# A change to a kernel

A Trainium2 kernel in Tile. Each change is traced through the code before it is run; then its result is given, and at the end why.

## The inputs

From the reference program:

~~~python
D_MODEL = 1024
BATCH = 1
SEQ = 512
DEPTH = 2
N_MIXERS = 3
POOL_WINDOWS = (2, 4, 8, 16)
POOL_GROUPS = len(POOL_WINDOWS)
POOL_GROUP_DIM = D_MODEL // POOL_GROUPS
SGU_CHUNK = 128
SGU_WIDTH = D_MODEL
SGU_HEAD_DIM = 128
SGU_HEADS = SGU_WIDTH // SGU_HEAD_DIM
MLA_HEADS = 16
MLA_Q_LORA = 256
MLA_KV_LORA = 128
MLA_NOPE = 128
MLA_ROPE = 64
MLA_V = 128
ROPE_THETA = 10000.0
Q_BLOCK = 128
D_FF = 4 * D_MODEL
RMS_EPS = 1e-6
LN_EPS = 1e-5
MAX_POS_OFFSET = 4096
N_POOL_LAYERS = len(range(0, DEPTH, N_MIXERS))
N_SGU_LAYERS = len(range(1, DEPTH, N_MIXERS))
N_MLA_LAYERS = len(range(2, DEPTH, N_MIXERS))
kernel_name = 'hybrid_pool_sgu_mla_decoder'
~~~

The reference program's inputs, by name, type and shape:

~~~text
x: float32 [1, 512, 1024]
c: float32 [1, 1024]
positions: int32 [1, 512]
ada_w: float32 [2, 1024, 6144]
ada_b: float32 [2, 6144]
norm_mix_g: float32 [2, 1024]
norm_mlp_g: float32 [2, 1024]
pool_w: float32 [1, 4, 256, 256]
pool_scale: float32 [1, 1024]
sgu_w_in: float32 [1, 1024, 2048]
sgu_ln_g: float32 [1, 1024]
sgu_ln_b: float32 [1, 1024]
sgu_w_s: float32 [1, 8, 128, 128]
sgu_b_s: float32 [1, 8, 128]
sgu_w_out: float32 [1, 1024, 1024]
mla_w_dq_dkv: float32 [0, 1024, 448]
mla_q_norm_g: float32 [0, 256]
mla_kv_norm_g: float32 [0, 128]
mla_w_uq: float32 [0, 256, 3072]
mla_w_ukv: float32 [0, 128, 4096]
mla_w_o: float32 [0, 2048, 1024]
mlp_w1: float32 [2, 1024, 4096]
mlp_w2: float32 [2, 4096, 1024]
final_g: float32 [1024]
~~~

## The kernel

This version passes the check below. Parts that the changes do not touch are left out, as marked.

~~~python
from contextlib import ExitStack
import concourse.bass as bass
import concourse.tile as tile
from concourse import mybir
from concourse._compat import with_exitstack
F32 = mybir.dt.float32
F32R = mybir.dt.float32r
AF = mybir.ActivationFunctionType
ALU = mybir.AluOpType
PSUM = bass.MemoryType.PSUM
PE = mybir.EngineType.PE
P = 128
D = 1024
S = 512
KD = D // P
NT = S // P
HEADS = 8
RMS_EPS = 1e-6
LN_EPS = 1e-5
SWEEP = 7
# ... lines 21 to 26 stand in the diff
    return 24 * n + 2 * k
def c_sh(n, k):
    return 24 * n + 2 * k + 1
def c_g(n, k):
    return 24 * n + 16 + k
LOADS = """
    x m20 ag2 m22 m21 m23 gt11 pw2 gt10 m12 m10 m13 m11 m33 ag0 m01 pw1 m02 m00 m03 m32 m30 ag3 pw0 m31
    n11 pw3 raw0 n00 n21 n01 raw1
"""
# ... lines 36 to 42 left out
GM = [0, 2, 3]
GT = [1]
BUSY = {"rowc": 10, "gm2": 7, "win2": 3, "gm3": 2, "rb": 2, "sweep": 4}
EARLY = 2
@with_exitstack
def decoder_kernel(ctx: ExitStack, tc: tile.TileContext, xtok, vecs, rows, fgrow, ada0, adag, ada1, pool_w, w1s, w1f, w1b, w2, w_v, w_u, w_o, wsT, lnp, bs, out):
    nc = tc.nc
    V, A, G, T = nc.vector, nc.scalar, nc.gpsimd, nc.tensor
    ctx.enter_context(tc.manual_schedule(engines={PE}))
    big = ctx.enter_context(tc.tile_pool(name="big", bufs=1))
    w4 = ctx.enter_context(tc.tile_pool(name="w4", bufs=3))
    wts = ctx.enter_context(tc.tile_pool(name="wts", bufs=5))
    cp = ctx.enter_context(tc.tile_pool(name="cp", bufs=1))
    sm = ctx.enter_context(tc.tile_pool(name="sm", bufs=3))
    ps = ctx.enter_context(tc.tile_pool(name="ps", bufs=4, space=PSUM))
    xz = ctx.enter_context(tc.tile_pool(name="xz", bufs=4, space=PSUM))
    ALL = slice(None)
    tok = [slice(P * t, P * t + P) for t in range(NT)]
    def shift(pool, words):
        if words % LINE:
            pool.tile([P, words % LINE], F32, name="shift", tag=f"shift{len(shifts)}", bufs=1)
            shifts.append(words)
# ... lines 65 to 67 left out
    def bank(name, pool=None):
        pool = pool or ps
        return pool.tile([P, S], F32, name=name, tag="mm" if pool is ps else "xz")
# ... lines 71 to 75 left out
    G.memset(mhalf, -0.5)
    ident = cp.tile([P, P], F32, name="ident")
    G.memset(ident, 0.0)
    G.affine_select(out=ident, in_=ident, compare_op=ALU.not_equal, fill=1.0, base=0, pattern=[[-1, P]], channel_multiplier=1)
# ... lines 80 to 82 left out
    def slot(tag, shape, name, dt=F32):
        pool = big if tag in ("P0", "P1", "P2", "P3", "R0", "R1", "R2", "S6", "S7") else late[0]
        return pool.tile(shape, dt, name=name, tag=tag)
    def hparts(tags):
        return [slot(t, [P, 2, 2, S], "hb", F32R) for t in tags]
    h_ = hparts(["P0", "P1", "P2", "P3"])
    x_ = [slot(f"R{h}", [P, 2, D], f"x{h}") for h in range(2)]
    slot("R2", [P, 8, 256], "pad")
    h32 = [slot(f"S{6 + j}", [P, 4, S], "h32") for j in range(2)]
    cb = big.tile([P, D], F32, name="cb", tag="cb")
    gb = big.tile([P, D], F32, name="gb", tag="gb")
    shift(big, 16)
    def X(t):
        return x_[t // 2][:, t % 2]
    def H(k, c):
        return h_[k // 2][:, 0, k % 2, c], h_[k // 2][:, 1, k % 2, c]
    def H2(k, c):
        return h_[k // 2][:, 0, :, c], h_[k // 2][:, 1, :, c]
# ... lines 101 to 108 stand in the diff
        return wts.tile([P, D], dt, name=tag, tag=tag)
    def wpair():
        return wtile("wh"), wtile("wl")
    def split(r, n=1):
        h, l = wpair()
        for q in range(n):
            c = slice(D // n * q, D // n * (q + 1))
            A.activation(h[:, c], r[:, c], AF.Copy)
            V.tensor_tensor(l[:, c], r[:, c], f32(h[:, c]), ALU.subtract)
        return h, l
    def cut(hl_, *ix):
        return hl_[0][ix], hl_[1][ix]
    def mm3(o, w, m, first, last, two={}, **kw):
        (wh, wl), (mh, ml) = w, m
        for q, (a, b) in enumerate(((wl, mh), (wh, ml), (wh, mh))):
            at = two.get(q)
            for c in (slice(0, at), slice(at, None)) if at else (ALL,):
                T.matmul(o[:, c], a, b[:, c], start=first and q == 0 and not c.start, stop=last and q == 2 and c.stop is None, **kw)
    def finish_mods(i, b, pm):
        V.tensor_tensor(mods[i][:, 2 * b : 2 * b + 2], pm, vec[:, V_ADAB + 48 * i + 2 * b : V_ADAB + 48 * i + 2 * b + 2], ALU.add)
        n, q = divmod(b, 12)
        if q < 8:
            g0 = (V_MIX, V_MLP)[n] + 8 * i + q
            V.scalar_tensor_tensor(scl[i][n][:, q : q + 1], mod(i, 2 * b), 1.0, vec[:, g0 : g0 + 1], ALU.add, ALU.mult)
    pmv = {}
    def ada_tile(i, t, src, get):
        r = get()
        nc.sync.dma_start(r, src)
        b, j = divmod(t, 2)
        if j == 0:
            pmv[i, b] = sm.tile([P, 2], F32, name="pmv", tag="pmv")
        V.scalar_tensor_tensor(r, r, 1.0, cb, ALU.mult, ALU.mult, accum_out=pmv[i, b][:, j : j + 1])
        if j == 1:
            finish_mods(i, b, pmv.pop((i, b)))
    def get4():
        return w4.tile([P, D], F32, name="ada", tag="w4")
    def ada_pair(i, b, src, tag):
        r = slot(tag, [P, 2, D], "ada")
        nc.sync.dma_start(r, src.rearrange("q p c -> p q c"))
        pm = sm.tile([P, 2], F32, name="pmv", tag="pmv")
        for j in range(2):
            V.scalar_tensor_tensor(r[:, j], r[:, j], 1.0, cb, ALU.mult, ALU.mult, accum_out=pm[:, j : j + 1])
        finish_mods(i, b, pm)
    dram = ctx.enter_context(tc.tile_pool(name="dram", bufs=1, space=bass.MemoryType.DRAM))
    def spread_cols(cols, name):
        po = bank("pb")[0:KD, 0:P]
        T.transpose(po, cols, ident)
        r = sm.tile([KD, P], F32, name="line", tag="line", bufs=1)
        A.activation(r, po, AF.Copy)
        line = dram.tile([KD, P], F32, name=name)
        G.dma_start(line, r)
        G.dma_start(gb, line.rearrange("(o k) p -> o (k p)", o=1).to_broadcast([P, D]))
    xd = {}
    def spill(h):
        xd[h] = dram.tile([P, 2, D], F32, name=f"xd{h}")
        G.dma_start(xd[h], x_[h])
    def reload(h, tag):
        x_[h] = slot(tag, [P, 2, D], f"x{h}")
        nc.sync.dma_start(x_[h], xd[h])
    def power(v, n):
        r = sm.tile([P, n], F32, name="rr", tag=f"rr{n}")
        G.tensor_tensor(r, v, mhalf[:, 0:n], ALU.pow)
        return r
    def rsqrt(src, mul, eps, n):
        v = sm.tile([P, n], F32, name="rv", tag=f"rv{n}")
        V.tensor_scalar(v, src, mul, eps, ALU.mult, ALU.add)
        return power(v, n)
    with (
        tc.tile_pool(name="st", bufs=1) as st,
        tc.tile_pool(name="st2", bufs=2) as st2,
        tc.manual_schedule(engines={mybir.EngineType.DVE, mybir.EngineType.Activation, mybir.EngineType.SP}),
    ):
# ... lines 181 to 185 left out
        for g in range(4):
            G.memset(band[:, :, g], 1.0 / (2 << g))
        m = band.rearrange("p n g w -> p (n g) w")
        G.affine_select(out=m, in_=m, compare_op=ALU.is_ge, fill=0.0, base=0, pattern=[[0, 8], [1, W]], channel_multiplier=-1)
        for g in range(4):
            m = band[:, :, g]
            G.affine_select(out=m, in_=m, compare_op=ALU.is_ge, fill=0.0, base=(2 << g) - 1, pattern=[[0, 2], [-1, W]], channel_multiplier=1)
# ... lines 193 to 195 left out
        def edges():
            for g in range(4):
                win = 2 << g
                m = band[:, 0, g, : win - 1]
                V.scalar_tensor_tensor(m, edge[:, : win - 1], float(win), m, ALU.mult, ALU.mult)
            m = band.rearrange("p n g w -> p (n g) w")[:, :, 0:P]
            V.tensor_tensor(m, m, ident.unsqueeze(1).to_broadcast([P, 8, P]), ALU.subtract)
        ss = cp.tile([P, NT], F32, name="ss")
        sqs = {e: st.tile([P, D], F32, name=f"sq{j}") for j, e in enumerate((V, A))}
        def squares(out, t, c, on):
            j = sqs[on][:, 0 : c.stop - c.start]
            if on is A:
                A.activation(j, X(t)[:, c], AF.Square, scale=D**-0.5, accum_out=out)
            else:
                V.scalar_tensor_tensor(j, X(t)[:, c], 1.0 / D, X(t)[:, c], ALU.mult, ALU.mult, accum_out=out)
        ca = st.tile([P, KD], F32, name="ca")
        A.activation(ca, vec[:, V_C : V_C + KD], AF.Silu)
        cab = st.tile([P, KD, P], F32, name="cab")
        psb = st.tile([P, D], F32, name="psb")
        def busy(name, o, what=None):
            what = cab.rearrange("p k c -> p (k c)") if what is None else what
            n = min(256, what.shape[-1])
            for _ in range(BUSY.get(name, 0)):
                T.matmul(o[:, 0:n], ones, what[:, 0:n], start=True, stop=True)
        def spread_row(o, r, f):
            for n in range(2):
                pc = bank("pc")
                if (r, n) == (0, 0):
                    busy("rowc", pc, ones)
                T.matmul(pc, ones[32 * r : 32 * r + 1, :], row[32 * r : 32 * r + 1, S * n : S * n + S], start=True, stop=True)
# ... lines 226 to 236 left out
        tiles, taken, nslot = {}, {tag: [] for tag in ("w4", "wh", "wl")}, [0]
        queue = LOADS.split()
        pw = st.tile([P, KD, 256], F32, name="pw")
        def places(name):
            kind = name.rstrip("0123456789")
# ... lines 242 to 244 left out
        def load(name):
            kind, d = name.rstrip("0123456789"), [int(c) for c in name if c.isdigit()]
            for j, (pool, tag) in enumerate(places(name)):
                r = pool.tile([P, D], F32, name="ada", tag=tag) if pool is w4 else wtile(tag, F32)
                src = {"ag": lambda g: adag[GM.index(g), j], "m": lambda g, q: ada0[4 * g + q], "gt": lambda g, q: ada0[32 + 2 * GT.index(g) + q], "n": lambda k, q: ada0[16 + 2 * k + q]}[kind]
# ... lines 250 to 287 left out
        def gm(g):
            po = pgs[g] = bank("pg", xz)[:, 0:256]
# ... lines 290 to 312 left out
        def windows(g):
            for k in (2 * g, 2 * g + 1):
                po = pqs[k] = bank("pq")
# ... lines 316 to 324 left out
        def product(g):
            for h in range(2):
                po = pos[g, h] = bank("po", xz).rearrange("p (t c) -> p t c", t=2)
# ... lines 328 to 334 left out
        def add(g, h):
            c = slice(256 * g, 256 * g + 256)
            V.tensor_tensor(x_[h][:, :, c], x_[h][:, :, c], pos.pop((g, h)), ALU.add)
# ... lines 338 to 347 left out
        def turned(g):
            for k in (2 * g, 2 * g + 1):
                A.activation(xf(k), pxs.pop(k), AF.Copy)
# ... lines 351 to 356 left out
        def n_fin(k):
            for q in range(2):
                c, b = c_sc(1, k) + q, V_ADAB + c_sc(1, k) + q
                A.activation(mod(0, c), pm2[k][:, q : q + 1], AF.Identity, bias=vec[:, b : b + 1])
            g = vec[:, V_MLP + k : V_MLP + k + 1]
            A.activation(scl[0][1][:, k : k + 1], mod(0, c_sc(1, k)), AF.Identity, scale=g, bias=g)
        def sweep_load(k):
            r = st2.tile([P, D], F32, name="raw", tag="raw")
            nc.sync.dma_start(r[:, 0 : P * SWEEP], w1s[k])
            wk[k] = [r[:, 0 : P * SWEEP]]
        def sweep_hi(k):
            wk[k] += [t[:, 0 : P * SWEEP] for t in wpair()]
            A.activation(wk[k][1], wk[k][0], AF.Copy)
        def sweep_lo(k):
            V.tensor_tensor(wk[k][2], wk[k][0], f32(wk[k][1]), ALU.subtract)
# ... lines 372 to 374 left out
        def sum3():
            V.tensor_reduce(s3, ssg[:, :, 0:3], mybir.AxisListType.X, ALU.add)
            V.tensor_scalar(s3, s3, RMS_EPS, None, ALU.add)
        def tot():
            V.tensor_tensor(s3, s3, ssg[:, :, 3], ALU.add)
            rt.append(power(s3, NT))
        def spread_norms():
            rbs.append(bank("rb", xz))
            busy("rb", rbs[0])
            for t in range(NT):
                r = rt[1][:, t : t + 1]
                if t % 2:
                    V.tensor_scalar(diag[:, t], ident, r, None, ALU.mult)
                else:
                    A.activation(diag[:, t], ident, AF.Copy, scale=r)
                T.matmul(rbs[0][:, tok[t]], ones, diag[:, t], start=True, stop=True)
        def norm_hi(k):
            t = xf(k)
            V.scalar_tensor_tensor(t, t, scl[0][1][:, k : k + 1], rbs[0], ALU.mult, ALU.mult)
            A.activation(H(k, ALL)[0], t, AF.Identity, bias=mod(0, c_sh(1, k)))
        def norm_lo(k):
            h, l = H(k, ALL)
            V.scalar_tensor_tensor(l, xf(k), mod(0, c_sh(1, k)), f32(h), ALU.add, ALU.subtract)
        def norm_out(k):
            A.activation(xf(k), xf(k), AF.Identity, bias=mod(0, c_sh(1, k)))
        work = dict(
            rowc=lambda: spread_row(cb, 0, AF.Silu),
            rowp=lambda: spread_row(psb, 2, AF.Copy),
            cab=lambda: V.tensor_copy(cab, ca.unsqueeze(2).to_broadcast([P, KD, P])),
            sq=lambda t, on=A: squares(ss[:, t : t + 1], t, slice(0, D), on),
            sm=sums_of, rms=rms, edge=edges, bandr=bands, m=m, n=n_, nf=n_fin, fin=fin, gm=gm, gt=gt, gc=gc, bc=bc, we=we,
            win=windows, pd=pooled, pr=product, ad=add, tn=turn, td=turned, s=lambda _: sum3(), tot=tot,
# ... lines 407 to 409 left out
        for op in WORK.split():
            on_v, op = op.endswith("V"), op.rstrip("V")
            kind, d = op.rstrip("0123456789"), [int(c) for c in op if c.isdigit()]
            work[kind](*d, *([V] if on_v else []))
            loads()
        sweep = [bank("po", xz) for _ in range(SWEEP - 4)] + [bank("po") for _ in range(4)]
        busy("sweep", sweep[0])
        for k in range(KD):
            norm_hi(k)
            if k + 1 < KD:
                queue += [n for n in (f"n{k + 1}0", f"raw{k + 1}", f"n{k + 1}1") if n not in LOADS]
# ... lines 421 to 435 left out
            (xh, xl), (wh, wl) = H(k, ALL), wk[k][1:]
            fs = [slice(P * f, P * f + P) for f in range(SWEEP)]
            for f in range(EARLY):
                T.matmul(sweep[f], wl[:, fs[f]], xh, start=(k == 0), stop=False)
                T.matmul(sweep[f], wh[:, fs[f]], xh, start=False, stop=False)
            for f in range(EARLY):
                T.matmul(sweep[f], wh[:, fs[f]], xl, start=False, stop=(k == KD - 1))
            for f in range(EARLY, SWEEP):
                mm3(sweep[f], ((wh[:, fs[f]], wl[:, fs[f]])), (xh, xl), k == 0, k == KD - 1)
    late.append(ctx.enter_context(tc.tile_pool(name="late", bufs=1)))
    shift(late[0], PAD)
    ORDER = (1, 5, 6, 3, 7, 2, 4)
    IN_X = (1, 6, 7, 4)
    CHAIN = {5: (0, 1), 6: (1, 1), 4: (1, 0)}
    TAKES = {1: (0, 0), 2: (0, 0), 6: (0, 1), 3: (0, 1), 5: (1, 1), 7: (1, 1), 4: (1, 0)}
    first, half = slice(0, 256), slice(256, 512)
    def minus(o, p, q):
        V.tensor_tensor(o, p, q, ALU.subtract)
    def parts(o, a):
        A.activation(o[0], a, AF.Copy)
        V.tensor_tensor(o[1], a, f32(o[0]), ALU.subtract)
    class Sums:
        def __init__(self):
            self.of = {1: lambda k: H(k, first), 2: lambda k: H(4 + k, first), 4: lambda k: H(4 + k, half), 7: lambda k: H(k, half)}
        def step(self, n):
            def a(r, j):
                return h32[j][:, :, 256 * r : 256 * r + 256]
            def operand(m, tag):
                t = slot(tag, [P, 2, 4, 256], "as", F32R)
                self.of[m] = lambda k: (t[:, 0, k], t[:, 1, k])
                return t[:, 0], t[:, 1]
            if n == 0:
                minus(a(1, 1), a(1, 0), a(1, 1))
                parts(operand(5, "R2"), a(1, 1))
            elif n == 1:
                minus(a(1, 1), a(1, 1), a(0, 0))
                parts(operand(6, "R0"), a(1, 1))
            elif n == 2:
                minus(a(0, 0), a(0, 0), a(1, 0))
                V.tensor_tensor(a(1, 1), a(1, 1), a(0, 1), ALU.add)
                parts(operand(3, "R1"), a(1, 1))
# ... lines 477 to 483 stand in the diff
        TS = ["T0", "T2", "T1", "R2"]
        gs, ys, asums = {}, {}, Sums()
        def G_(c, r, j):
            at = c // 2, r, j
            if at not in gs:
                gs[at] = slot(GS[4 * at[0] + 2 * r + j], [P, 2, 4, 256], "g")
            return gs[at][:, c % 2]
        def y(t, dh):
            if t // 2 not in ys:
                ys[t // 2] = slot(YS[t // 2], [P, 2, D], "y")
            return ys[t // 2][:, t % 2, S * dh : S * dh + S]
        def square(t):
            A.activation(t, t, AF.Square)
# ... lines 497 to 504 stand in the diff
            return split(raw4(w1f[u - SWEEP]))
        def f_run(u, w):
            po = bank("po")
            wv = w[0].rearrange("p (k c) -> p k c", k=KD), w[1].rearrange("p (k c) -> p k c", k=KD)
# ... lines 509 to 524 stand in the diff
            c, j, m = u
            def b(r, n):
                return blk(c, j, r, n)
            def add(o, r, n):
                G.dma_start(o, w1b[i, 2 * c + j, r, n], accum_op=ALU.add)
            t = b(0, 0)
            if m in (5, 6):
                V.tensor_tensor(t, t, b(*CHAIN[m]), ALU.add)
            if m == 5:
                add(b(0, 1), 1, 1)
            wb = b(1, 1) if m == 3 else b(1, 0) if m == 2 else b(0, 1) if m == 7 else t
            w = split(wb)
            if m == 6:
                add(t, *CHAIN[4])
            for at in more.get(u, ()):
                blk(*at)
            return w
        XS, ZS = {}, {}
        def s_run(u, w):
            c, j, m = u
# ... lines 545 to 551 stand in the diff
                for k in range(4):
# ... lines 553 to 581 stand in the diff
                return G_(c, r, j)
            a = {1: q(0, 0), 5: q(1, 0), 6: q(1, 0), 3: q(0, 0), 7: q(1, 0), 2: q(0, 1), 4: q(1, 1)}[m]
            if m == 5:
                minus(a, a, q(1, 1))
            elif m == 6:
                minus(a, a, q(0, 0))
            elif m == 3:
                V.tensor_tensor(a, q(0, 1), q(1, 0), ALU.add)
            elif m == 7:
                V.scalar_tensor_tensor(a, a, -1.0, q(1, 1), ALU.mult, ALU.subtract)
            o = slot(f"R{c % 2}", [P, 2, 4, 2, P], "o", F32R)
            parts((o[:, 0].rearrange("p a h t -> p a (h t)"), o[:, 1].rearrange("p a h t -> p a (h t)")), a)
            if m == 1 and c not in ts:
# ... lines 595 to 610 stand in the diff
        XB, ZB = {}, {}
        def p_run(u, ready):
            c, m = u
            o, w = ready
            banks = XB if m in IN_X else ZB
            start, stop = c == 0 and m in (1, 5, 2), c == 3 and m in (4, 3, 2)
            if start:
                for hf in range(2):
                    banks[hf] = bank("pm", ps if m == 2 else xz)
            end = m == 4 and c == 3
            for n in range(8):
                p, hf = (n % 4, n // 4) if end else (n // 2, n % 2)
                wv = cut(w[p // 2], ALL, slice(S * (p % 2), S * (p % 2) + S))
                if (end and i and hf):
                    continue
                mm3(banks[hf], cut(o, ALL, p, hf), wv, start and p == 0, stop and p == 3, skip_group_check=True)
                if end and p == 3 and hf == 0:
                    final(2, 0, 0, S, banks[0], None)
            if end:
                if i == 0:
                    final(3, 0, 0, S, banks[1], None)
                else:
                    for n in range(2):
                        cs = slice(256 * n, 256 * n + 256)
                        for p in range(4):
                            wv = cut(w[p // 2], ALL, slice(S * (p % 2) + cs.start, S * (p % 2) + cs.stop))
                            mm3(banks[1][:, cs], cut(o, ALL, p, 1), wv, False, p == 3, skip_group_check=True)
                        final(3, 0, cs.start, 256, banks[1][:, cs], None)
                return
            if c < 3:
                return
            r, dh = TAKES[m]
            for hf in range(2):
# ... lines 644 to 678 stand in the diff
                continue
            if kind == "x":
                u()
                continue
            x = real.index(n)
            s = 0
            for m in real[x:]:
                s += items[units[m][0]]
                if s > 5 and m != n:
# ... lines 688 to 697 stand in the diff
        tmp = sm.tile([P, S], F32, name="tmp", tag="tmp")[:, 0:n]
        xt = X(t)[:, c0 : c0 + n]
        if y is not None:
            V.tensor_tensor(y, y, src, ALU.add)
        V.tensor_tensor(tmp, src if y is None else y, gb[:, c0 : c0 + n], ALU.mult)
        V.tensor_tensor(xt, xt, tmp, ALU.add)
        if t not in sums:
            sums[t] = sm.tile([P, 4], F32, name="sums", tag=f"sums{t}", bufs=1), []
        s, cs = sums[t]
        A.activation(tmp, xt, AF.Square, scale=D**-0.5, accum_out=s[:, len(cs) : len(cs) + 1])
        cs.append(c0)
        if len(cs) == 2:
            V.tensor_scalar(s[:, 3:4], s[:, 0:1], s[:, 1:2], RMS_EPS, ALU.add, ALU.add)
        elif len(cs) == 3:
            V.tensor_tensor(s[:, 3:4], s[:, 3:4], s[:, 2:3], ALU.add)
    def rms(t):
        return power(sums.pop(t)[0][:, 3:4], 1)
    def normed(hf, i, n):
        xs = []
        x2 = slot(f"R{hf}", [P, 2, D], "xs") if n else None
        for r in range(2):
            t = x2[:, r] if n else w4.tile([P, D], F32, name="xs", tag="w4")
            A.activation(t, X(2 * hf + r), AF.Copy, scale=rms(2 * hf + r))
            xs.append(t)
        c = slice(256 * hf, 256 * hf + 256)
        if (i, n, hf) == (1, 0, 0):
            h_[:] = hparts(["S0", "S1", "S2", "S3"])
        if (i, n, hf) == (1, 1, 0):
            h32[:] = [slot(f"P{j}", [P, 4, S], "h32") for j in range(2)]
            h_[:] = hparts(["S0", "S1", "S2", "S3"])
        for k in range(0, KD, 2):
            px = bank("px")
            for q in range(2):
                for r in range(2):
                    T.transpose(px[:, 256 * q + P * r : 256 * q + P * r + P], xs[r][:, P * (k + q) : P * (k + q) + P], ident)
            tt = h32[k // 4][:, k % 4 : k % 4 + 2, c] if i and n else sm.tile([P, 2, 256], F32, name="tt", tag="tmp")
            for q in range(2):
                a, b = scl[i][n][:, k + q : k + q + 1], mod(i, c_sh(n, k + q))
                if q:
# ... lines 737 to 748 stand in the diff
    def spread(i, name):
        return lambda: spread_cols(mods[i][:, c_g(1, 0) : c_g(1, 0) + KD], name)
# ... lines 751 to 781 stand in the diff
        for hf in range(2):
            ts = (2 * hf, 2 * hf + 1)
            pos = {t: bank("po", xz) for t in ts}
            for k in range(KD):
                for t in ts:
                    mm3(pos[t], H(k, tok[t]), wv(k), k == 0, k == KD - 1)
                if k == LATE and (ch, hf) == (0, 0):
                    normed(1, 1, 0)
            for t in ts:
                A.activation(vt[t][:, ch], pos[t], AF.Gelu)
    for t in range(NT):
        v = vt[t]
        stt = sm.tile([P, 2, V.BN_STATS_DIM], F32, name="stt", tag="stt")
        for ch in range(2):
            V.bn_stats(stt[:, ch, :], v[:, ch])
        ag = sm.tile([P, V.BN_AGGR_DIM], F32, name="ag", tag="ag")
        V.bn_aggr(ag, stt)
# ... lines 799 to 807 stand in the diff
    ex[0:0] = [lambda q=q: ada_tile(1, q, ada1[8 + q], get4) for q in range(16, 24)]
    def do_u(n):
        for q in range(n, min(n + 3, KD)):
            if q not in wu:
                if q % 2 == 0:
                    ur[q // 2] = slot(("R1", "R2")[q // 2 % 2], [P, 2, D], "ur")
                    nc.sync.dma_start(ur[q // 2], w_u[q : q + 2].rearrange("q p c -> p q c"))
                wu[q] = split(ur[q // 2][:, q % 2])
        po = bank("po")
# ... lines 817 to 823 stand in the diff
                ex.pop(0)()
    def do_mix(hd):
# ... lines 826 to 834 stand in the diff
        h, l = gt2[hd // 2][:, hd % 2, 0], gt2[hd // 2][:, hd % 2, 1]
        A.activation(h, u[hd], AF.Copy)
        V.tensor_tensor(l, u[hd], f32(h), ALU.subtract)
        gt[hd] = h, l
    for op in "u0 u1 u2 u3 m0 u4 m1 m2 u5 m3 m4 u6 m5 u7 m6 m7".split():
        (do_u if op[0] == "u" else do_mix)(int(op[1]))
    for dh in range(2):
        wo = blocks(w_o[dh])
        early = 6 if dh == 0 else KD
        pos = {}
        for t, ks in ((0, range(early)), (1, range(early)), (0, range(early, KD)), (1, range(early, KD)), (2, range(KD)), (3, range(KD))):
            if t not in pos:
                pos[t] = bank("po", xz)
            for k in ks:
                mm3(pos[t], cut(gt[k], ALL, tok[t]), wo(k), k == 0, k == KD - 1)
            if KD - 1 in ks:
                gated(t, S * dh, S, pos[t])
                if ex:
                    ex.pop(0)()
                if dh == 1 and t == 2:
# ... lines 855 to 857 left out
    def load_fg():
        fgb.append(big.tile([P, D], F32, name="fgb", tag="cb"))
        nc.sync.dma_start(fgb[0], fgrow.rearrange("(o a) -> o a", o=1).to_broadcast([P, D]))
    def out_rows(t):
        r = rms(t)
        for j in range(2):
            c = slice(S * j, S * j + S)
            V.scalar_tensor_tensor(X(t)[:, c], X(t)[:, c], r, fgb[0][:, c], ALU.mult, ALU.mult)
            nc.sync.dma_start(out[t, :, j], X(t)[:, c])
    done = []
    def last1(t, dh, c0, n, src, y):
        gated(t, S * dh + c0, n, src, y)
        done.append(t)
# ... lines 871 to 874 left out
        xt = X(t)
        if done.count(t) == 1:
            V.tensor_tensor(xt[:, S:D], xt[:, S:D], fgb[0][:, S:D], ALU.mult)
        elif done.count(t) == 2:
            V.tensor_tensor(xt[:, 0:256], xt[:, 0:256], fgb[0][:, 0:256], ALU.mult)
        else:
            r = rms(t)
            A.activation(xt[:, S:D], xt[:, S:D], AF.Copy, scale=r)
            nc.scalar.dma_start(out[t, :, 1], xt[:, S:D])
# ... lines 884 to 903 stand in the diff
        sh, sc, g = (8 * (3 * n + m) for m in range(3))
        for k in range(KD):
            tiles += [sc + k, sh + k]
        tiles += [g + k for k in range(KD)]
    return tiles
def _lay_out(inp):
    import numpy as np
    def f(name):
        return np.asarray(inp[name], dtype=np.float32)
    def cols(v):
        return v.reshape(-1, P).T
    def fmajor(w, ct):
        return w.reshape(KD, P, -1, ct).transpose(2, 1, 0, 3).reshape(-1, P, KD * ct)
    def halves(w):
        return w.reshape(4, 2, P, 2, S).transpose(3, 0, 2, 1, 4)
    order = _ada_columns()
    d = {}
    d["xtok"] = f("x")[0].reshape(NT, P, D)
    adab = f("ada_b").reshape(2, 48, P)[:, order]
# ... lines 923 to 925 left out
    aw = f("ada_w").reshape(2, D, 48, P)[:, :, order]
# ... lines 927 to 929 left out
    d["ada1"] = np.concatenate([v0[40:48], aw[1].transpose(1, 2, 0)])
    d["pool_w"] = f("pool_w")[0].reshape(8, P, 256).transpose(1, 0, 2)
    w1 = f("mlp_w1")
    d["w1s"] = w1[0].reshape(KD, P, -1)[:, :, 0 : P * SWEEP]
    d["w1f"] = fmajor(w1[0][:, P * SWEEP : D], P)
    d["w1b"] = w1.reshape(2, 2, 4, P, 8, 2, 256).transpose(0, 4, 1, 5, 3, 2, 6).reshape(2, 8, 2, 2, P, D)
    w2 = f("mlp_w2").reshape(2, 4, 2, 4, P, 2, S)
    d["w2"] = w2.transpose(0, 1, 2, 5, 4, 3, 6)
# ... lines 938 to 941 left out
    d["wsT"] = f("sgu_w_s")[0].transpose(2, 0, 1)
    d["lnp"] = np.concatenate([f("sgu_ln_g")[0], f("sgu_ln_b")[0]])
    d["bs"] = f("sgu_b_s")[0].reshape(-1)
    return {k: np.ascontiguousarray(v) for k, v in d.items()}
def kernel(**inputs):
# ... lines 947 to 950 left out
    for name, a in _lay_out(inputs).items():
        arrays[f"in_{name}"] = a
        args.append(nc.dram_tensor(f"in_{name}", a.shape, mybir.dt.from_np(a.dtype), kind="ExternalInput").ap())
    args.append(nc.dram_tensor("out_0", (4, P, 2, S), F32, kind="ExternalOutput").ap())
# ... lines 955 to 958 left out
    return o.reshape(1, S, D)
~~~

## The check

Each version is built for the chip and then run in the instruction-level simulator with its race detector on. The run must end, and the outputs must be finite and agree with the reference within bounds. A version can fail by a data race, a semaphore race, a deadlock, NaN or inf, wrong values, a read of memory that it has not written, or a refusal by the build. The simulator fills memory that was never written with NaN and refuses most reads of bytes that still belong to an earlier tile. Tile gives a tile its slot at its first write; tiles of one tag take their slots in the order in which the code first writes them, while other ready work may be reordered; a deadlock over slots is found when the kernel is built.

## Change 1, to the kernel above

~~~diff
--- before.py
+++ after.py
@@ -21,6 +21,8 @@
 LATE = 5
 PAD = 112
 BLK = 3
+EX = 6
+EXW, EXE = 8, 2.2
 LINE = 128
 V_C, V_ADAB, V_MIX, V_MLP, V_N = 0, 8, 104, 120, 136
 def c_sc(n, k):
@@ -101,8 +103,8 @@
     shift(sm, 64)
     def mod(i, c):
         return mods[i][:, c : c + 1]
-    def raw4(src):
-        r = w4.tile([P, D], F32, name="raw", tag="w4")
+    def raw4(src, name="raw"):
+        r = w4.tile([P, D], F32, name=name, tag="w4")
         nc.sync.dma_start(r, src)
         return r
     def wtile(tag, dt=F32R):
@@ -477,7 +479,7 @@
             else:
                 for k in (0, 2):
                     parts(H2(k, half), a(0, 0)[:, k : k + 2])
-    def mlp(i, extra, units, final):
+    def mlp(i, extra, wait, every, units, final):
         GS = ["S0", "S1", "S4", "S5", "S2", "S3", "S6", "S7"] if i == 0 else ["S4", "S5", "S6", "S7", "P2", "P0", "P3", "P1"]
         YS = ["P0", "P1"] if i == 0 else ["S0", "S1"]
         XT = ["P2", "P3"] if i == 0 else ["S2", "S3"]
@@ -497,8 +499,12 @@
         def put(f, po):
             c, q = divmod(f, 8)
             j, p = divmod(q, 4)
-            for r in range(2):
-                A.activation(G_(c, r, j)[:, p], po[:, 256 * r : 256 * r + 256], AF.Relu)
+            with tc.high_priority():
+                for r in range(2):
+                    A.activation(G_(c, r, j)[:, p], po[:, 256 * r : 256 * r + 256], AF.Relu)
+        def squares(f):
+            c, q = divmod(f, 8)
+            j, p = divmod(q, 4)
             for r in range(2):
                 square(G_(c, r, j)[:, p])
         def f_prep(u):
@@ -509,16 +515,15 @@
             for k in range(KD):
                 mm3(po, cut(wv, ALL, k), H(k, ALL), k == 0, k == KD - 1)
             put(u, po)
+            squares(u)
         blks = {}
+        def chain(c):
+            for q in range(2):
+                t = blks[c, q, 0, 0] = slot(f"T{c % 2}{q}", [P, D], f"ch{c}{q}q")
+                nc.sync.dma_start(t, w1b[i, 2 * c + q, 0, 0])
         def blk(c, j, r, n):
             if (c, j, r, n) not in blks:
-                if (r, n) == (0, 0):
-                    t = slot(f"T{c % 2}", [P, 2, D], "ch")
-                    nc.sync.dma_start(t, w1b[i, 2 * c : 2 * c + 2, 0, 0].rearrange("q p c -> p q c"))
-                    for q in range(2):
-                        blks[c, q, 0, 0] = t[:, q]
-                else:
-                    blks[c, j, r, n] = raw4(w1b[i, 2 * c + j, r, n])
+                blks[c, j, r, n] = raw4(w1b[i, 2 * c + j, r, n], f"raw{c}{j}{r}{n}q")
             return blks[c, j, r, n]
         more = {}
         def s_prep(u):
@@ -545,7 +550,7 @@
             banks = XS if m in IN_X else ZS
             start, stop = m in (1, 5, 2), m in (4, 3, 2)
             if start:
-                banks[c, j] = bank("po", xz if m in IN_X else ps)
+                banks[c, j] = bank(f"b{c}{j}{m}q", xz if m in IN_X else ps)
             po = banks[c, j].rearrange("p (a t) -> p a t", a=2)
             wv = w[0].rearrange("p (k c) -> p k c", k=4), w[1].rearrange("p (k c) -> p k c", k=4)
             for f in range(2):
@@ -553,29 +558,37 @@
                     mm3(po[:, f], cut(wv, ALL, k, slice(P * f, P * f + P)), asums.of[m](k), start and f + k == 0, stop and f + k == 4, skip_group_check=True)
             r, n = TAKES[m]
             t = G_(c, r, j)[:, 2 * n : 2 * n + 2]
-            if m == 1:
-                A.activation(t, po, AF.Copy)
-                firsts.add((c, j))
-                return
-            if m in (6, 5):
-                A.activation(t, po, AF.Copy)
-                return
-            if m == 2:
-                V.tensor_tensor(t, t, po, ALU.add)
-            elif m == 3:
-                V.tensor_tensor(t, po, t, ALU.subtract)
-            elif m == 7:
-                V.tensor_tensor(t, t, po, ALU.subtract)
-            A.activation(t, po if m == 4 else t, AF.Relu)
-            square(t)
-        firsts = set()
+            with tc.high_priority():
+                if m in (1, 6, 5):
+                    A.activation(t, po, AF.Copy)
+                elif m == 2:
+                    V.tensor_tensor(t, t, po, ALU.add)
+                elif m == 3:
+                    V.tensor_tensor(t, po, t, ALU.subtract)
+                elif m == 7:
+                    V.tensor_tensor(t, t, po, ALU.subtract)
+                else:
+                    A.activation(t, po, AF.Relu)
+            if m in (2, 3, 7):
+                A.activation(t, t, AF.Relu)
+            if m in (2, 3, 7, 4):
+                square(t)
         ts, b2 = {}, {}
         def t_load(c):
-            ts[c] = slot(TS[c], [P, 4, S], "bt")
-            nc.sync.dma_start(ts[c], w2[i, c, 0, 0])
+            if c == 3:
+                t = slot("R2", [P, 2, D], "bt")
+                ts[c] = [t[:, q] for q in range(2)]
+            else:
+                ts[c] = [slot(f"{TS[c]}{q}", [P, D], "bt") for q in range(2)]
+            for q in range(2):
+                nc.sync.dma_start(ts[c][q], piece(c, 0, 0, q))
+        def piece(c, r, n, q):
+            return w2[i, c, r, n][:, 2 * q : 2 * q + 2].rearrange("p a b -> p (a b)")
         def b_load(c):
-            b2[c] = slot(XT[c % 2], [P, 4, S], "b")
-            nc.sync.dma_start(b2[c], w2[i, c, 1, 1])
+            t = slot(XT[c % 2], [P, 2, D], "b")
+            b2[c] = [t[:, q] for q in range(2)]
+            for q in range(2):
+                nc.sync.dma_start(b2[c][q], piece(c, 1, 1, q))
         def p_prep(u):
             c, m = u
             def q(r, j):
@@ -595,16 +608,13 @@
                 t_load(c)
             if m == 3 and c not in b2:
                 b_load(c)
-            if m == 2:
-                w = [split(raw4(w2[i, c, 1, 0][:, 2 * k : 2 * k + 2].rearrange("p a b -> p (a b)"))) for k in range(2)]
-            else:
-                wb = b2[c] if m in (3, 7) else ts[c]
-                w = [split(wb[:, 2 * k : 2 * k + 2].rearrange("p a b -> p (a b)")) for k in range(2)]
-            nxt = {1: 5, 5: 6, 6: 4}.get(m)
-            if nxt:
-                G.dma_start(ts[c], w2[i, c, *CHAIN[nxt]], accum_op=ALU.add)
-            if m == 3:
-                G.dma_start(b2[c], w2[i, c, 0, 1], accum_op=ALU.add)
+            nxt = {1: CHAIN[5], 5: CHAIN[6], 6: CHAIN[4], 3: (0, 1)}.get(m)
+            w = []
+            for q in range(2):
+                r = raw4(piece(c, 1, 0, q)) if m == 2 else (b2 if m in (3, 7) else ts)[c][q]
+                w.append(split(r))
+                if nxt:
+                    G.dma_start(r, piece(c, *nxt, q), accum_op=ALU.add)
             if m == 7 and c + 2 < 4:
                 b_load(c + 2)
             return (o[:, 0], o[:, 1]), w
@@ -644,35 +654,30 @@
                 t = 2 * r + hf
                 yt = y(t, dh)
                 if m in (1, 5, 6):
-                    A.activation(yt, banks[hf], AF.Copy, scale=-1.0 if m == 6 else 1.0)
+                    with tc.high_priority():
+                        A.activation(yt, banks[hf], AF.Copy, scale=-1.0 if m == 6 else 1.0)
                 elif m in (3, 7):
-                    V.tensor_tensor(yt, yt, banks[hf], ALU.subtract if m == 7 else ALU.add)
+                    with tc.high_priority():
+                        V.tensor_tensor(yt, yt, banks[hf], ALU.subtract if m == 7 else ALU.add)
                 else:
                     final(t, dh, 0, S, banks[hf], yt)
         def sum_up(t, dh):
             final(t, dh, 0, S, y(t, dh), None)
         run_ = {"f": f_run, "s": s_run, "p": p_run}
         prep = {"f": f_prep, "s": s_prep, "p": p_prep}
-        calls = dict(sum=sum_up, tl=t_load, a=asums.step, put=put, xl=lambda h: reload(h, XT[h]))
+        calls = dict(sum=sum_up, tl=t_load, bl=b_load, cl=chain, a=asums.step, put=put, sq=squares, xl=lambda h: reload(h, XT[h]))
         items = {"f": 1, "s": 1, "p": 2}
         ss_ = [u for k, u in units if k == "s"]
-        order = []
-        for c, j, m in ss_:
-            for at in {1: [(c, j, 0, 0)], 2: [(c, j, 1, 0)], 5: [(c, j, 0, 1)], 6: [(c, j, 1, 1)], 3: [(c, j, 1, 1)], 7: [], 4: []}[m]:
-                if at not in order:
-                    order.append(at)
         need = {}
         for n, (c, j, m) in enumerate(ss_):
-            for at in {1: [(c, j, 0, 0)], 2: [(c, j, 1, 0)], 5: [(c, j, 0, 1)], 6: [(c, j, 1, 1)]}.get(m, []):
+            for at in {2: [(c, j, 1, 0)], 5: [(c, j, 0, 1)], 6: [(c, j, 1, 1)]}.get(m, []):
                 need.setdefault(at, n)
         for at, n in need.items():
             if n >= BLK:
                 more.setdefault(ss_[n - BLK], []).append(at)
         real = [n for n, (k, u) in enumerate(units) if k in prep]
         ready = {}
-        extra = list(extra)
-        pace, at = max(0.4, len(extra) / max(1, 0.9 * len([1 for k, u in units if k == "s"]))), 0
-        done_s = 0
+        extra, n_s, total = list(extra), 0, len(extra)
         for n, (kind, u) in enumerate(units):
             if kind in calls:
                 calls[kind](*u)
@@ -688,10 +693,10 @@
                     break
                 if m not in ready:
                     ready[m] = prep[units[m][0]](units[m][1])
-            while at < len(extra) and at < pace * (done_s + 1):
-                extra[at]()
-                at += 1
-            done_s += 1
+            if kind == "s":
+                n_s += 1
+                while extra and n_s >= wait + every * (total - len(extra)):
+                    extra.pop(0)()
             run_[kind](u, ready[n])
     sums = {}
     def gated(t, c0, n, src, y=None):
@@ -737,12 +742,14 @@
                     A.activation(tt[:, q], px[:, 256:512], AF.Identity, bias=b, scale=a)
                 else:
                     V.tensor_scalar(tt[:, q], px[:, 0:256], a, b, ALU.mult, ALU.add)
-            parts(H2(k, c), tt)
+            if (i, n, hf) != (1, 1, 1):
+                parts(H2(k, c), tt)
     def s_units(c, j, ms=ORDER):
         return [("s", (c, j, m)) for m in ms]
     def p_units():
         us = [("p", (c, m)) for m in (1, 5, 6) for c in range(4)]
-        us += [("p", u) for u in ((0, 3), (1, 3), (0, 7), (2, 3), (1, 7), (3, 3), (2, 7), (3, 7))]
+        us += [("p", u) for u in ((0, 3), (1, 3), (0, 7), (1, 7), (2, 3), (3, 3), (2, 7), (3, 7))]
+        after(us, ("p", (1, 5)), ("bl", (0,)), ("bl", (1,)))
         us += [("p", (0, 2)), ("xl", (0,)), ("xl", (1,)), ("p", (1, 2)), ("sum", (0, 1)), ("sum", (1, 1)), ("p", (2, 2)), ("p", (3, 2))]
         us += [("p", (0, 4)), ("sum", (2, 1)), ("sum", (3, 1)), ("p", (1, 4)), ("p", (2, 4)), ("p", (3, 4))]
         return us
@@ -751,31 +758,36 @@
     def after(us, at, *what):
         n = us.index(at) + 1
         us[n:n] = what
-    ex = [lambda q=q: ada_pair(0, 20 + q, ada1[2 * q : 2 * q + 2], "T2") for q in range(4)]
-    ex += [lambda q=q: ada_pair(1, q, ada1[8 + 2 * q : 10 + 2 * q], "T2") for q in range(8)]
-    us = [("put", (f, sweep[f])) for f in range(SWEEP)] + [("f", 7), ("a", (0,))]
-    us += s_units(1, 0, (1, 2)) + [("a", (1,))] + s_units(1, 1, (1, 2)) + [("a", (2,))] + s_units(1, 0, (5, 6)) + [("a", (3,))]
-    us += s_units(1, 0, (3, 7, 4)) + s_units(1, 1, (5, 6, 3, 7, 4))
-    for c in (2, 3):
-        for j in range(2):
-            us += s_units(c, j)
+    def ada_slot(t):
+        return lambda: slot(f"T2{t % 2}", [P, D], "ada")
+    ex = [lambda q=q: ada_tile(0, 40 + q, ada1[q], ada_slot(q)) for q in range(8)]
+    ex += [lambda q=q: ada_tile(1, q, ada1[8 + q], ada_slot(q)) for q in range(EX)]
+    us = [("cl", (1,)), ("cl", (2,))] + [("put", (f, sweep[f])) for f in (3, 0, 1, 2, 4, 5, 6)] + [("f", 7), ("a", (0,))]
+    us += s_units(1, 0, (1, 2)) + [("a", (1,)), ("sq", (0,)), ("sq", (1,))] + s_units(1, 1, (1, 2)) + [("a", (2,)), ("sq", (2,)), ("sq", (3,))] + s_units(1, 0, (5, 6)) + [("a", (3,)), ("sq", (4,)), ("sq", (5,)), ("sq", (6,))]
+    us += s_units(1, 0, (3, 7)) + s_units(1, 1, (5,)) + s_units(1, 0, (4,)) + s_units(1, 1, (6, 3, 7)) + s_units(2, 0, (1,)) + s_units(1, 1, (4,)) + [("cl", (3,))]
+    us += s_units(2, 0, ORDER[1:]) + s_units(2, 1) + s_units(3, 0) + s_units(3, 1)
     after(us, ("s", (2, 1, 2)), ("x", spread(0, "gain0")))
     after(us, ("s", (3, 1, 3)), ("tl", (0,)))
     us += p_units()
     after(us, ("p", (1, 4)), ("x", lambda: normed(0, 1, 0)))
-    mlp(0, ex, us, lambda t, dh, c0, n, src, y: gated(t, S * dh + c0, n, src, y))
+    at = us.index(("p", (1, 5)))
+    for q in range(EX, 16):
+        us.insert(at + 1, ("x", lambda q=q: ada_tile(1, q, ada1[8 + q], get4)))
+        at += 2
+    mlp(0, ex, EXW, EXE, us, lambda t, dh, c0, n, src, y: gated(t, S * dh + c0, n, src, y))
     def blocks(src):
         w = [split(raw4(src[q].rearrange("p a b -> p (a b)"))) for q in range(4)]
         return lambda k: cut(w[k // 2], ALL, slice(S * (k % 2), S * (k % 2) + S))
     v2 = [slot(f"P{r}", [P, 2, D], "v") for r in range(2)]
     vt = [v2[t // 2][:, t % 2].rearrange("p (a b) -> p a b", a=2) for t in range(NT)]
-    lnt = slot("T0", [P, 2, D], "lnt")
-    wb = slot("T1", [P, 2, HEADS, P], "wsbs")
-    nc.sync.dma_start(lnt, lnp.rearrange("(o a b) -> o a b", o=1, a=2).to_broadcast([P, 2, D]))
-    nc.sync.dma_start(wb[:, 0], wsT)
-    nc.sync.dma_start(wb[:, 1], bs.rearrange("(o a b) -> o a b", o=1, a=HEADS).to_broadcast([P, HEADS, P]))
+    lnt = [slot(f"T0{n}", [P, D], "lnt") for n in range(2)]
+    wb = [slot(f"T1{n}", [P, HEADS, P], "wsbs") for n in range(2)]
+    for n in range(2):
+        nc.sync.dma_start(lnt[n], lnp[D * n : D * n + D].rearrange("(o a) -> o a", o=1).to_broadcast([P, D]))
+    nc.sync.dma_start(wb[0], wsT)
+    nc.sync.dma_start(wb[1], bs.rearrange("(o a b) -> o a b", o=1, a=HEADS).to_broadcast([P, HEADS, P]))
     G.affine_select(
-        out=wb[:, 0], in_=wb[:, 0], compare_op=ALU.is_ge, fill=0.0, base=0, pattern=[[0, HEADS], [1, P]], channel_multiplier=-1
+        out=wb[0], in_=wb[0], compare_op=ALU.is_ge, fill=0.0, base=0, pattern=[[0, HEADS], [1, P]], channel_multiplier=-1
     )
     for ch in range(2):
         wv = blocks(w_v[ch])
@@ -799,9 +811,9 @@
         r = rsqrt(ag[:, 1:2], 1.0, LN_EPS, 1)
         V.tensor_scalar(v, v, ag[:, 0:1], r, ALU.subtract, ALU.mult)
         for n, op in ((0, ALU.mult), (1, ALU.add)):
-            V.tensor_tensor(v, v, lnt[:, n].rearrange("p (a b) -> p a b", a=2), op)
+            V.tensor_tensor(v, v, lnt[n].rearrange("p (a b) -> p a b", a=2), op)
     u, gt, wu = {}, {}, {}
-    u4 = [slot(tag, [P, 4, S], "u") for tag in ("T2", "R0")]
+    u4 = [slot(f"T2{n}", [P, 2, S], "u") for n in range(2)] + [slot("R0", [P, 4, S], "u")]
     ur, gt2 = {}, {}
     ex = [lambda: spread_cols(mods[1][:, c_g(0, 0) : c_g(0, 0) + KD], "gainm")]
     ex += [lambda q=q: ada_tile(1, q, ada1[8 + q], get4) for q in range(24, 40)]
@@ -817,7 +829,7 @@
         wv = wu[n][0].rearrange("p (k c) -> p k c", k=KD), wu[n][1].rearrange("p (k c) -> p k c", k=KD)
         for k in range(KD):
             mm3(po, cut(wv, ALL, k), H(k, ALL), k == 0, k == KD - 1)
-        u[n] = u4[n // 4][:, n % 4]
+        u[n] = u4[n // 2][:, n % 2] if n < 4 else u4[2][:, n - 4]
         A.activation(u[n], po, AF.Gelu)
         for _ in range(3):
             if ex:
@@ -826,9 +838,9 @@
         po = bank("po", xz)
         ch, c0 = hd // 4, P * (hd % 4)
         for t in range(NT):
-            T.matmul(po[:, tok[t]], vt[t][:, ch, c0 : c0 + P], wb[:, 0, hd], start=True, stop=True)
+            T.matmul(po[:, tok[t]], vt[t][:, ch, c0 : c0 + P], wb[0][:, hd], start=True, stop=True)
         p4 = po.rearrange("p (a b) -> p a b", a=4)
-        V.tensor_tensor(p4, p4, wb[:, 1, hd, :].unsqueeze(1).to_broadcast([P, 4, P]), ALU.add)
+        V.tensor_tensor(p4, p4, wb[1][:, hd, :].unsqueeze(1).to_broadcast([P, 4, P]), ALU.add)
         V.tensor_tensor(u[hd], po, u[hd], ALU.mult)
         if hd % 2 == 0:
             gt2[hd // 2] = slot(f"S{4 + hd // 2}", [P, 2, 2, S], "gt", F32R)
@@ -884,20 +896,25 @@
             V.scalar_tensor_tensor(xt[:, 256:S], xt[:, 256:S], r, fgb[0][:, 256:S], ALU.mult, ALU.mult)
             V.tensor_scalar(xt[:, 0:256], xt[:, 0:256], r, None, ALU.mult)
             nc.sync.dma_start(out[t, :, 0], xt[:, 0:S])
-    ex = [lambda q=q: ada_pair(1, 20 + q, ada1[48 + 2 * q : 50 + 2 * q], "T2") for q in range(4)]
+    ex = [lambda q=q: ada_tile(1, 40 + q, ada1[48 + q], ada_slot(q)) for q in range(8)]
+    def h_late():
+        for k in (4, 6):
+            parts(H2(k, slice(256, 512)), h32[1][:, k - 4 : k - 2, 256:512])
     def second():
         normed(1, 1, 1)
         spill(1)
-    us = s_units(0, 0, (1, 2)) + s_units(0, 1, (1,)) + [("x", second)] + s_units(0, 1, (2,)) + s_units(1, 0, (1, 2)) + [("a", (n,)) for n in range(4)]
-    us += s_units(0, 0, (5, 6, 3, 7, 4)) + s_units(0, 1, (5, 6, 3, 7, 4)) + s_units(1, 0, (5, 6, 3, 7, 4)) + s_units(1, 1)
-    for c in (2, 3):
-        for j in range(2):
-            us += s_units(c, j)
+    us = [("cl", (0,)), ("cl", (1,))] + s_units(0, 0, (1, 2)) + s_units(0, 1, (1,)) + [("x", second), ("a", (0,))] + s_units(0, 1, (2,)) + [("a", (1,)), ("x", h_late)] + s_units(1, 0, (1, 2)) + [("a", (2,))] + s_units(1, 1, (1, 2)) + [("a", (3,))]
+    for n, (c, j) in enumerate(((0, 0), (0, 1), (1, 0), (1, 1), (2, 0))):
+        us += s_units(c, j, (5,) if c < 2 else (1,))
+        if n:
+            us += s_units((n - 1) // 2, (n - 1) % 2, (4,)) + ([("cl", (c + 1,))] if n in (2, 4) else [])
+        us += s_units(c, j, (6, 3, 7) if c < 2 else ORDER[1:])
+    us += s_units(2, 1) + s_units(3, 0) + s_units(3, 1)
     after(us, ("s", (2, 1, 2)), ("x", spread(1, "gain1")))
     after(us, ("s", (2, 1, 4)), ("x", load_fg))
     after(us, ("s", (3, 1, 3)), ("tl", (0,)))
     us += p_units()
-    mlp(1, ex, us, last1)
+    mlp(1, ex, 30, 2, us, last1)
 def _ada_columns():
     tiles = []
     for n in range(2):
~~~

### Trace

**Step 1, the diff in order.**
- Constants: `EX`, `EXW, EXE` are new.
- `raw4` gains a name; its tag `w4` stays.
- `mlp` takes `wait, every`.
- `put` loses its squares, which become the `sq` call.
- `chain` loads `w1b[..,0,0]` into tags `T{c%2}{q}`, [P, D] each, in place of one [P, 2, D].
- `s_run` is regrouped, with high priority on the bank reads.
- `t_load`/`b_load` go by halves; `p_prep` issues its accumulating DMAs per half.
- Extras are paced by `n_s`.
- `normed` skips `parts` for (1, 1, 1).
- `p_units` swaps (1,7) with (2,3) and adds `bl`.
- mlp 0's unit list and ada tiles (tags `T20`, `T21`) change.
- `lnt`, `wb` and `u4` are split over tags.
- mlp 1: `h_late`, a new unit order, extras with wait 30 and every 2.

**Step 2, space and tags.** `T0`, `T1`, `T2` were [P, 2, D] F32, 8 KiB per partition each. They become two tags of 4 KiB each, so the total is unchanged. `u4` takes `T20`, `T21` as [P, 2, S], 4 KiB, plus `R0` at 8 KiB. `TS[3]` is `R2`, kept whole by the branch `if c == 3`. No growth.

**Step 3, does a chain tile take its slot while the earlier one is still needed?** In mlp 0, `cl(1)` takes T10/T11 and `cl(2)` takes T00/T01. `cl(3)` retakes T10/T11 after `s(1,1,4)`. The last reads of chain 1 are the split in the preps of (1,0,4) and (1,1,4), both traced before. In mlp 1, `cl(2)` stands at n=2 after (0,1,4), with (0,0,4) at n=1; `cl(3)` stands at n=4 after (1,1,4). The look-ahead stops past five items, so (2,0,1) is first prepared at (1,0,4), after `cl(2)`. `tl(0)` follows (3,1,3), when chain 2 is finished. T10/T11 for `ts[2]` are taken once p(2,1) is prepared, after (3,1,4). Closed by the unit order.

**Step 4, PSUM slots.** The sweep holds three `xz` and four `ps` banks. f=7 needs a `ps` bank, and f=3 is the first in `ps`; `put` now begins with 3, so that bank is freed first. In mlp 1, the X banks opened by m=1 are (0,0), (0,1), (1,0), (1,1): four, equal to `bufs=4`. The next, (2,0,1), comes after (0,0,4), (0,1,4) and (1,0,4). `normed` takes `px` from `ps`. Slots suffice.

**Step 5, squares.** `G_` is written by Relu for f=0..6 and squared by `sq` 0..6; `f_run` squares 7. Each f appears once. In `s_run`, m=2, 3, 7 get Relu and square, and m=4 gets Relu from `po` and square. The values match the old form.

**Step 6, mlp 0 extras.** There are 8 + 6 = 14 tiles, due at n_s = 8, 11, 13, 15, 17, 19, 22, 24 for the first eight. The 14th is due at 36.6, so 37 of 42. `spread(0, "gain0")` follows (2,1,2). Counting: 15 units up to (1,1,4), six more of (2,0) give 21, and (2,1) runs 1, 5, 6, 3, 7, 2, so (2,1,2) is the 27th. Columns 40 to 47 of `mods[0]` are complete at 24. The other ten tiles of layer 1 stand between the p units well before (1,4), where `normed(0, 1, 0)` reads them. In time.

**Step 7, mlp 1 extras.** The same question is asked of `mlp(1, ex, 30, 2, us, last1)`. `ex` is `ada_tile(1, 40 + q, ...)` for q=0..7, and the test is `n_s >= wait + every * (total - len(extra))`. The tiles run at n_s = 30, 32, 34, 36, 38, 40, 42, 44.
The s units count as follows: 8 before the loop; n=0 ends at 12, n=1 at 17, n=2 at 22, n=3 at 27. At n=4, (2,0,1) is 28, (1,1,4) is 29, and `ORDER[1:]` ends at 35. (2,1) then runs 36 to 42, with m=2 sixth, at 41.
`after(us, ("s", (2, 1, 2)), ("x", spread(1, "gain1")))` therefore calls `spread_cols` after unit 41, when six tiles have been traced. It reads `mods[1][:, c_g(1, 0) : c_g(1, 0) + KD]`, columns 40 to 47. Columns 46 and 47 are written by `finish_mods(1, 23)`, called by tile 47 at n_s = 44, three units later.

**Step 8, can anything still order that write first?** `kind == "x"` runs `u()` at once, so the transpose is traced ahead of the write, and Tile then orders the write behind the read. The other layer 1 tiles are 0 to 15, 16 to 23 and 24 to 39; none writes 46 or 47. The allocation of `mods` is in the lines left out, and no printed line fills it. The memory is NaN there. The transpose gives `po` rows 6 and 7 NaN; `line` is copied from `po`, and the last 256 columns of `gb` come from those rows. `gated` with dh=1 multiplies by `gb` and adds to X; a NaN in `gb` would make the row sum, and with it `rms(t)`, NaN for the whole row.

**Step 9, `h_late`.** What does `h32[1][:, :, 256:512]` hold when it runs? `normed(1, 1, 1)` fills it, but `("a", (0,))` follows: `minus(a(1, 1), a(1, 0), a(1, 1))` overwrites that very range. `("a", (1,))` then subtracts `a(0, 0)`. Only after that does `h_late` split it into `H2(4..7, half)`. The operand of m=4, `H(4 + k, half)`, was the untouched quarter before; now it equals the operand of m=6. All m=4 products of mlp 1 are wrong, though finite: a second, independent fault.

**Step 10, remaining places.** The accumulating DMA per half goes to `r`, just read by `split`; Tile orders that write behind the read. It is issued from GpSimd, as the Trainium skill's DMA page requires for accumulation. `b_load(2)` and `b_load(3)` follow the m=7 splits of c=0 and 1, so the swap is harmless. `wb[0]` and `lnt[n]` are filled by their own DMAs before use.

**Step 11, weighing.** Two faults hold on every schedule. The wrong m=4 operand is only a matter of values. The unwritten columns 46 and 47 put NaN into `po`, which hides the finite error. The forecast is NaN. Should an unseen line prefill `mods`, wrong values would remain.

Verdict before the run: it produces NaN or inf (chance of passing: 3 in 100).

### Result

The version produced NaN or inf.

~~~text
NonfiniteError: pb_6206 has 256 nan elements, 25%
~~~

## Trying a fix

Steps 7 and 8 found it: the 256 NaN elements of `pb_6206`, 25% of 8 by 128, are rows 6 and 7, columns 46 and 47. Pacing must finish before unit 41; delaying `spread` would outlast `cb`, retaken by `load_fg`. Step 9's `h_late` is mended too.

~~~diff
--- before.py
+++ after.py
@@ -904,5 +904,5 @@
         normed(1, 1, 1)
         spill(1)
-    us = [("cl", (0,)), ("cl", (1,))] + s_units(0, 0, (1, 2)) + s_units(0, 1, (1,)) + [("x", second), ("a", (0,))] + s_units(0, 1, (2,)) + [("a", (1,)), ("x", h_late)] + s_units(1, 0, (1, 2)) + [("a", (2,))] + s_units(1, 1, (1, 2)) + [("a", (3,))]
+    us = [("cl", (0,)), ("cl", (1,))] + s_units(0, 0, (1, 2)) + s_units(0, 1, (1,)) + [("x", second), ("x", h_late), ("a", (0,))] + s_units(0, 1, (2,)) + [("a", (1,))] + s_units(1, 0, (1, 2)) + [("a", (2,))] + s_units(1, 1, (1, 2)) + [("a", (3,))]
     for n, (c, j) in enumerate(((0, 0), (0, 1), (1, 0), (1, 1), (2, 0))):
         us += s_units(c, j, (5,) if c < 2 else (1,))
@@ -915,5 +915,5 @@
     after(us, ("s", (3, 1, 3)), ("tl", (0,)))
     us += p_units()
-    mlp(1, ex, 30, 2, us, last1)
+    mlp(1, ex, 24, 2, us, last1)
 def _ada_columns():
     tiles = []
~~~

The eight tiles now run at units 24 to 38, before `spread` after 41 and before `load_fg` after 42 takes the slot of `cb`. `h_late` reads the second token half before `("a", (0,))` overwrites it, so m=4 regains its operand. `T20` and `T21` are free by then, and no tile is added. A third fault in the reordered second MLP, hidden by the NaN, is the main risk; passing is likely. Chance of passing: 88 in 100.

The patched version passed the check.

The run confirms the two hunks together, neither of them alone and not on a chip. The patch cures both faults; it gives up `h_late`'s postponement past two sum steps. "Pacing must finish before unit 41" is too strict: a tile at 41 still precedes `spread`. "delaying `spread` would outlast `cb`" is wrong: `spread_cols` never reads `cb`; tile 47 does, and no run tried that delay.

## Why change 1 failed

The rule that decides is the code's trace order: a read traced before the write is kept ahead of it by dependency tracking. In the first kernel the `spread(1, "gain1")` call stood too, but its pace of 0.4 had all four pairs traced by the 8th unit. For `h_late` the rule is the same: its split was traced after two in-place updates of the range and so reads the updated values; in the first kernel `parts` ran inside `normed`, before them. A chip would multiply by whatever columns 46 and 47 held and would use the wrong m=4 operand, so it is harmed (not run).

The trace in hindsight. The forecast was right, and steps 7 and 8 decided it; their recount of the units stands.

The result settles the doubt that step 8 left on the omitted allocation of `mods`: nothing usable had filled those columns.

Step 9's second fault stands in the code, and the patched version mends it by splitting before `("a", (0,))`. The unit (0, 0, 4) is the 14th, so m=4 products with the wrong operand come before the NaN transpose, but the failing run stopped at the NaN before any output was compared. The effect of the wrong operand on the output is not shown.

To carry over. When a change re-paces deferred work by a unit counter, compute the counter at which the last piece is traced and compare it with the counter at the first reader of its result. When a change postpones a read of a buffer updated in place, check which updates now come before that read.
